# A change to a kernel

A Trainium2 kernel in raw Bass. Each change is traced through the code before it is run; then its result is given, and at the end why.

## The inputs

From the reference program:

~~~python
D_MODEL = 1024
BATCH = 1
SEQ = 512
DEPTH = 1
DEC_BATCH = 8
DEC_SEQ = 8
PAST_LEN = 2048
PAGE_SIZE = 128
MIX_WIDTH = D_MODEL
HEAD_DIM = 64
NSA_HEADS = 8
NSA_KV_HEADS = 2
NSA_GROUP = NSA_HEADS // NSA_KV_HEADS
NSA_WIDTH = NSA_HEADS * HEAD_DIM
KV_WIDTH = NSA_KV_HEADS * HEAD_DIM
CMP_BLOCK = 32
CMP_HIDDEN = 2 * HEAD_DIM
SEL_BLOCK = 64
TOP_N = 16
WINDOW = 512
Q_BLOCK = 128
N_BRANCH = 3
ATTN_SCALE = HEAD_DIM ** -0.5
MLSTM_HEADS = 4
MLSTM_WIDTH = MIX_WIDTH - NSA_WIDTH
MLSTM_DH = MLSTM_WIDTH // MLSTM_HEADS
MLSTM_CONV = 4
MLSTM_CHUNK = 64
D_FF = ((8 * D_MODEL // 3 + 127) // 128) * 128
FFN_CONV = 3
EPS = 1e-6
NEG_INF = -1e30
SEL_PRIORITY = 1e4
IN_SPLITS = (NSA_WIDTH, 2 * KV_WIDTH, 2 * KV_WIDTH, 2 * KV_WIDTH, NSA_HEADS * N_BRANCH,
             MLSTM_WIDTH, MLSTM_WIDTH, MLSTM_WIDTH, MLSTM_HEADS, MLSTM_HEADS)
N_IN = sum(IN_SPLITS)
kernel_name = 'hymba_mlstm_nsa_convffn_step'
~~~

The reference program's inputs, by name, type and shape:

~~~text
x_prompt: float32 [1, 512, 1024]
x_sample: float32 [8, 8, 1024]
cache_cmp: float32 [1, 160, 128, 2, 2, 64]
cache_sel: float32 [1, 160, 128, 2, 2, 64]
state_win: float32 [1, 8, 512, 2, 2, 64]
state_mlstm_C: float32 [1, 8, 4, 128, 128]
state_mlstm_n: float32 [1, 8, 4, 128]
state_mlstm_m: float32 [1, 8, 4]
state_mlstm_conv: float32 [1, 8, 3, 512]
state_ffn_conv: float32 [1, 8, 2, 5632]
page_table: int32 [8, 16]
g_mix: float32 [1, 1024]
w_in: float32 [1, 1024, 2848]
w_out: float32 [1, 1024, 1024]
w_mconv: float32 [1, 4, 512]
b_mconv: float32 [1, 512]
w_mq: float32 [1, 4, 128, 128]
w_mk: float32 [1, 4, 128, 128]
b_ig: float32 [1, 4]
b_fg: float32 [1, 4]
g_mhead: float32 [1, 4, 128]
m_skip: float32 [1, 512]
pe_cmp: float32 [1, 2, 32, 64]
w_cmp1: float32 [1, 2, 2048, 128]
w_cmp2: float32 [1, 2, 128, 64]
g_nsa: float32 [1, 512]
g_ffn: float32 [1, 1024]
w_up: float32 [1, 1024, 5632]
w_fconv: float32 [1, 3, 5632]
w_down: float32 [1, 2816, 1024]
g_final: float32 [1024]
~~~

## The kernel

This version passes the check below. Parts that the changes do not touch are left out, as marked.

~~~python
import concourse.bass as bass
from concourse import mybir
from contextlib import ExitStack
F32 = mybir.dt.float32
I32 = mybir.dt.int32
F32R = mybir.dt.float32r
ALU = mybir.AluOpType
ACT = mybir.ActivationFunctionType
AX = mybir.AxisListType
P = 128
D = 1024
KD = D // P
SEQ = 512
NB, TS = 8, 8
NSMP = NB * TS
T = SEQ + NSMP
# ... lines 17 to 19 left out
NTILE = 5
TROWS = [P] * 4 + [NSMP]
# ... lines 22 to 24 left out
MH = 4
# ... lines 26 to 48 left out
def hybrid_decoder_layer(nc, A, O):
    ctx = ExitStack()
    with ctx:
# ... lines 52 to 57 left out
        def S(name):
            if name not in made:
                made[name] = ctx.enter_context(nc.semaphore(name))
            return made[name]
        banks = ctx.enter_context(nc.psum_tensor("banks", [P, 8, 512], F32))
        ps = [banks[:, i, :] for i in range(8)]
# ... lines 64 to 70 left out
        ident = sb("ident", [P, P])
# ... lines 72 to 79 left out
        small = sb("small", [P, 8])
# ... lines 81 to 89 left out
        ktT, ktT_r = sb2("ktT", [P, 2, T])
# ... lines 91 to 94 left out
        gsig = sb("gsig", [P, NTILE, HEADS * 3])
# ... lines 96 to 98 left out
        c = carve(RC, [("qT", GRP * T), ("Qbd", NB * 64), ("uT", MH * UPW + 152), ("kv", NTILE * 768),
                       ("ucT", MH * T), ("moT", MH * T), ("mv", NTILE * MH * (P + 1))])
# ... lines 101 to 104 left out
        oatt = c["uT"][:, 0:NTILE * 512].rearrange("p (i f) -> p i f", i=NTILE)
        ucT = c["ucT"].rearrange("p (k t) -> p k t", k=MH)
        moT = c["moT"].rearrange("p (k t) -> p k t", k=MH)
        kv = c["kv"].rearrange("p (i f) -> p i f", i=NTILE)
        mv = c["mv"].rearrange("p (i h e) -> p i h e", i=NTILE, h=MH)
        a1 = carve(RA, [("xtok", NTILE * D)])
        xtok = a1["xtok"].rearrange("p (i f) -> p i f", i=NTILE)
        xs = RC[:, 5380:5380 + NTILE * D].rearrange("p (i f) -> p i f", i=NTILE)
        rstd_b, diag = RC[:, 16408:16408 + T], RA[:, 0:640].rearrange("p (i n) -> p i n", i=NTILE)
# ... lines 114 to 117 left out
        ss = sb("ss", [P, 2, NTILE])
# ... lines 119 to 142 left out
        a4 = carve(RA, [("hs", NTILE * MH * (P + 1)), ("vw", NTILE * P), ("rcol", 64), ("s2", 20), ("f1", 20), ("f2", 20),
                        ("f3", 20), ("slc", NB), ("wlb", NB), ("mcg", MH * 27), ("cpo", MH * P)])
        hs = a4["hs"].rearrange("p (i h e) -> p i h e", i=NTILE, h=MH)
        vw = a4["vw"].rearrange("p (i e) -> p i e", i=NTILE)
        rcol = a4["rcol"][:, 0:60].rearrange("p (k i h) -> p k i h", k=3, i=NTILE)
# ... lines 148 to 153 left out
        b4 = carve(RB, [("E", EW + NSMP), ("W", EW + NSMP), ("mqT", T), ("mkT", T), ("mk", NTILE * P), ("Cst", NB * P),
# ... lines 155 to 157 left out
        mk = b4["mk"].rearrange("p (i d) -> p i d", i=NTILE)
# ... lines 159 to 168 left out
        wqk = ktT[:, :, :].rearrange("p s t -> p (s t)")[:, 0:2 * MH * P].rearrange("p (w h e) -> p w h e", w=2, h=MH)
# ... lines 170 to 221 left out
        an = carve(c["kv"], [("sq", 2 * T), ("rms", T), ("rstd", T), ("sqsum", T)])
# ... lines 223 to 246 left out
        gB = ktT[:, :, :].rearrange("p s t -> p (s t)")[:, 0:D]
        sqs = kcT_s
        ssy = sb("ssy", [P, NTILE, KD])
        yrt = ss[:, 0, :]
        ytok = RA[:, 0:NTILE * D].rearrange("p (i f) -> p i f", i=NTILE)
# ... lines 252 to 259 left out
        jobs += [(n, "kv", i) for n in (4, 5, 6) for i in range(5)]
# ... lines 261 to 271 left out
        SPLIT_AT = {slab_first[n - 1] + (2 if jobs[slab_first[n - 1]][1] in ("kv", "mv") else 0): n for n in range(2, 11)}
# ... lines 273 to 285 left out
        CONV_JOB = jobs.index((4, "kv", 0))
# ... lines 287 to 309 left out
        def _(pool):
# ... lines 311 to 313 left out
            g.memset(small[:, 0:1], EPS)
            g.memset(small[:, 2:3], 0.0)
            g.memset(ss[:], 1.0)
            g.memset(small[:, 3:5], 1.0)
            g.memset(ident[:], 0.0)
# ... lines 319 to 321 left out
            g.affine_select(out=ident[:], in_=ident[:], compare_op=ALU.not_equal, fill=1.0, base=0,
# ... lines 323 to 339 left out
            g.affine_select(out=small[:, 4:5], in_=small[:, 4:5], compare_op=ALU.is_ge, fill=0.0, base=-31,
# ... lines 341 to 356 left out
            for i in range(NTILE):
                rows = TROWS[i]
                last = g.tensor_tensor(diag[0:rows, i, 0:rows], ident[0:rows, 0:rows],
                                       ss[0:rows, 1, i:i + 1].to_broadcast([rows, rows]), ALU.mult)
# ... lines 361 to 367 left out
            kv_job = [n for n, j in enumerate(jobs) if j[1] == "kv"][-1]
            pool.wait_ge(S("ev_act"), evac[kv_job][0])
            pool.wait_ge(S("ev_dve"), evac[kv_job][1])
            for br, (op, os) in enumerate((("cmp_p", "cmp_s"), ("sel_p", "sel_s"), ("win_p", None))):
                out_dma(pool, O[op][0, 0].rearrange("(i p) k h d -> p i (k h d)", p=P), kv[:, 0:4, br * 256:br * 256 + 256])
                if os:
                    out_dma(pool, O[os][0].rearrange("b t k h d -> (b t) (k h d)"), kv[0:NSMP, 4, br * 256:br * 256 + 256])
            for b in range(NB):
                out_dma(pool, O["win_s"][0, b, WIN - TS:WIN].rearrange("t k h d -> t (k h d)"),
                        kv[b * TS:(b + 1) * TS, 4, 512:768])
# ... lines 378 to 384 left out
            for b in range(2, NB):
                pool.wait_ge(S("c_packed"), 2 * (b - 1))
                gather(pool_cmp, b % 2, idx[:, b:b + 1])
                if b < 6:
                    i = b - 2
                    for q in range(4):
                        r0_ = 32 * q + 8 * i
                        pool.dma_start(ownp[r0_:r0_ + 8, :].rearrange("r (j d) -> r j d", j=16),
                                       kv[:, i, HD * q:HD * q + HD]).then_inc(S("own_in"), 16)
# ... lines 394 to 414 left out
            for h in range(MH):
# ... lines 416 to 418 left out
                for x in range(2):
                    pool.wait_ge(S("m_p7d"), 5 * h + 3 + x)
                    pool.dma_start(O["C_s"][0, 4 * x:4 * x + 4, h].rearrange("b e d -> e b d"),
                                   Cst[:, 4 * x:4 * x + 4, :]).then_inc(S(f"m_cout{x}"), 16)
                pool.wait_ge(S("m_p7d"), 5 * h + 5)
# ... lines 424 to 477 left out
        def _(act):
# ... lines 479 to 481 left out
            def turned_hi(k):
                act.wait_ge(S("x_turned"), TURNED[k])
                a.activation(xin_hi[:, k, 0:SEQ], ps[RAW_BANK[k % 4]][:, :], ACT.Copy,
                             scale=vcol[:, V_GMIX + k:V_GMIX + k + 1]).then_inc(S("xn_act"), 1)
            act.wait_ge(S("filled"), 1)
            a.activation(small[0:1, 6:7], small[0:1, 3:4], ACT.Sqrt)
# ... lines 488 to 491 left out
            def split_hi(n):
# ... lines 493 to 495 left out
                for k0, m, where in slab_hi[n % 2]:
                    last = a.activation(where, raw[RAW_OF[n]][:, 256 * k0:256 * (k0 + m)], ACT.Copy)
                last.then_inc(S("w_hi"), 1)
            def first_slab_hi(z):
# ... lines 500 to 502 left out
                a.activation(where[:, at], raw[0][:, at], ACT.Copy).then_inc(S("w_hi"), 1)
# ... lines 504 to 508 left out
            a.activation(xin_hi[:, :, SEQ:T], xsmp, ACT.Copy).then_inc(S("xn_act"), 1)
# ... lines 510 to 520 left out
            a.activation(ss[:, 1, :], ss[:, 0, :], ACT.Sqrt, bias=small[:, 0:1], scale=1.0 / D).then_inc(S("act_stat"), 1)
# ... lines 522 to 525 left out
            a.activation(rstd_b[:, 0:SEQ], ps[4][:, :], ACT.Copy)
            a.activation(rstd_b[:, SEQ:T], ps[1][:, 0:NSMP], ACT.Copy).then_inc(S("xn_act"), 1)
            act.wait_ge(S("wg_in"), 4 * 16)
            a.activation(wg_hi, b3["wg"], ACT.Copy).then_inc(S("w_hi"), 1)
            act.wait_ge(S("pool_step"), 3)
            for n, (_, kind, i) in enumerate(jobs):
                rows = TROWS[i]
                by = ss[0:rows, 1, i:i + 1]
                if n == MV_JOB:
                    act.wait_ge(S("rows_moved"), 16)
                if kind in ("kv", "mv") and i % 2:
# ... lines 537 to 540 left out
                elif kind == "kv" and i % 2:
                    at = 256 * (jobs[n][0] - 4)
                    a.activation(kv[0:rows, i, at:at + 256], of_rows(ps[n % 3], i), ACT.Copy, scale=by).then_inc(S("ev_act"), 1)
                elif kind == "mv" and i % 2:
                    h0 = 2 * (jobs[n][0] - 7)
                    a.activation(mv[0:rows, i, h0:h0 + 2, 0:P], of_rows(ps[n % 3], i).rearrange("p (h e) -> p h e", h=2),
                                 ACT.Copy, scale=by).then_inc(S("ev_act"), 1)
# ... lines 548 to 560 left out
                if n == GATE_JOB:
                    act.wait_ge(S("gates_dve"), 1)
                    a.activation(r0, r0, ACT.Exp, scale=-1.0).then_inc(S("act_stat"), 1)
                    act.wait_ge(S("act_stat"), 3)
                    a.activation(r0, r0, ACT.Ln, bias=small[0:MH, 3:4]).then_inc(S("act_stat"), 1)
                if n == GATE_JOB + 5:
                    act.wait_ge(S("gates_dve"), 2)
                    a.activation(frow, r3, ACT.Exp, scale=-1.0)
                    a.activation(r0, r0, ACT.Exp)
                    a.activation(r2[:, 0:NSMP], r2[:, 0:NSMP], ACT.Exp).then_inc(S("m_rows"), 1)
            act.sem_inc(S("c_xa"), 2)
            act.wait_ge(S("cols_made"), 3)
            a.activation(hb[:, 0:1], ps[5][:, 0:1], ACT.Copy)
            a.activation(hb[:, 1:2], ps[5][:, 1:2], ACT.Copy).then_inc(S("c_hid"), 2)
            act.wait_ge(S("c_hid"), 2)
            def turned_cols(b, n):
# ... lines 577 to 579 left out
                a.activation(XT[:, 2 * f:2 * f + 2, :, 32:32 + P], ps[f].rearrange("p (j h n) -> p j h n", j=2, h=2),
                             ACT.Copy).then_inc(S("c_xa"), 1)
            def own_cols():
                for z in range(2):
                    act.wait_ge(S("x_turned"), KD + 4 + z)
                    src = ps[6 + z].rearrange("p (j k h r) -> p j k h r", j=4, k=2, h=2)
                    for kvi in range(2):
                        to = XT[:, 4 * z:4 * z + 4, :, OWN_AT[kvi]:OWN_AT[kvi] + 32]
                        last = a.activation(to, src[:, :, kvi, :, :], ACT.Copy)
                last.then_inc(S("xn_act"), 1)
            def compress_act(b, s, w, between=lambda: None):
                for kvi in range(2):
                    turned_cols(b, 4 * kvi + 1)
                    turned_cols(b, 4 * kvi + 3)
                    if kvi == 0:
                        between()
                    act.wait_ge(S("c_mm"), b * 8 + (4 * kvi + 4 + 4))
                    act.wait_ge(S("c_kc"), b * 2 + (kvi + 1))
                    a.activation(hid[s][kvi][:, 0:w], ps[4 + kvi][:, 0:w], ACT.Silu,
                                 bias=hb[:, kvi:kvi + 1]).then_inc(S("c_hid"), 1)
            with act.Fori(0, NB // 2 - 1) as it:
                for s in range(2):
                    compress_act(it * 2 + s, s, P)
            compress_act(NB - 2, 0, P, own_cols)
            compress_act(NB - 1, 1, P + 32)
            def projected_act(h):
                act.wait_ge(S("m_proj"), h + 1)
                a.activation(mqT[:, 0:SEQ], ps[0][:, :], ACT.Copy)
                a.activation(mkT[:, 0:SEQ], ps[2][:, :], ACT.Copy, scale=KSCALE).then_inc(S("m_proja"), 1)
                a.activation(mk[:, 0:4, :], ps[4][:, :].rearrange("p (i d) -> p i d", i=4), ACT.Copy,
                             scale=KSCALE).then_inc(S("m_proja"), 1)
            def decays(h):
                act.wait_ge(S("m_e"), h + 1)
                for j in range(4):
                    dg = E[:, EOFF[j]:EOFF[j] + P]
                    a.activation(dg, dg, ACT.Exp)
                    if j < 3:
                        a.activation(E[:, EOFF[j] + P:EOFF[j + 1]], ps[3][:, (j + 1) * P:SEQ], ACT.Exp,
                                     bias=rcol[:, 0, j, h:h + 1])
                a.activation(E[0:NSMP, EW:EW + NSMP], E[0:NSMP, EW:EW + NSMP], ACT.Exp).then_inc(S("m_x"), 1)
            def head_squares(h):
                act.wait_ge(S("m_num"), h + 1)
                a.activation(hs[:, 0:3, h, :], ps[5][:, 0:3 * (P + 1)].rearrange("p (i e) -> p i e", i=3), ACT.Copy)\
                    .then_inc(S("m_numd"), 1)
                act.wait_ge(S("m_numd"), 2 * (h + 1))
                for i in range(NTILE):
                    rows = TROWS[i]
                    last = a.activation(W[0:rows, i * P:(i + 1) * P], hs[0:rows, i, h, 0:P], ACT.Square,
                                        accum_out=s2[0:rows, 4 * i + h:4 * i + h + 1])
                last.then_inc(S("m_sq"), 1)
            def head_root(h):
# ... lines 631 to 637 stand in the diff
                if h:
# ... lines 639 to 651 stand in the diff
                    if 5 * p + q >= 2:
                        act.wait_ge(S("s_sc"), 5 * p + q - 1)
                    a.activation(KTb[:, n % 4, :], ps[2 + n % 2], ACT.Copy).then_inc(S("s_kt"), 1)
            def exp_cmp(p):
                act.wait_ge(S("s_cb"), p + 1)
                for b2 in range(2):
                    r = slice(64 * b2, 64 * b2 + 64)
                    last = a.activation(pcd[r, r], ps[7][r, 16:80], ACT.Exp, bias=cols[p % 2][r, 0:1], scale=SCALE,
                                        accum_out=cols[p % 2][r, 1:2])
                last.then_inc(S("s_ce"), 1)
            def exp_sel(p, half):
                if half == 0:
                    act.wait_ge(S("s_bias"), 2 * p + 1)
                c0, c1 = ((0, 1024), (1024, PAST + TS))[half]
                a.activation(Ss[:, c0:c1], Ss[:, c0:c1], ACT.Exp, bias=cols[p % 2][:, 3:4], scale=SCALE,
                             accum_out=cols[p % 2][:, 6 + half:7 + half]).then_inc(S("s_se"), 1)
            def exp_win(p):
                act.wait_ge(S("s_bias"), 2 * p + 2)
                a.activation(Sw, Sw, ACT.Exp, bias=cols[p % 2][:, 2:3], scale=SCALE,
                             accum_out=cols[p % 2][:, 5:6]).then_inc(S("s_we"), 1)
            def weights_act(p, f):
                act.wait_ge(S("s_sT"), 5 * p + f + 1)
                if p:
                    act.wait_ge(S("s_pv"), p)
                a.activation(PT[:, 4 * f:4 * f + 4, :].rearrange("p j r -> p (j r)"), ps[5], ACT.Copy).then_inc(S("s_pta"), 1)
            for p in range(5):
# ... lines 678 to 683 stand in the diff
                    weights_act(p - 1, 1)
                if p < 4:
                    keys(p, 1)
                if p == 0:
                    keys(p, 2)
                if p < 3:
                    exp_cmp(p + 1)
                if 0 < p < 4:
                    keys(p, 2)
                if p:
                    exp_win(p - 1)
                if p == 4:
                    act.wait_ge(S("cmp_dve"), 1)
                    a.activation(Pc, Pc, ACT.Exp).then_inc(S("s_ce"), 1)
                if p:
                    weights_act(p - 1, 3)
                if p < 4:
                    keys(p, 3)
                    keys(p, 4)
                    exp_sel(p, 0)
            def exp_unit(u):
                _, i, _ = UNITS[u]
                n = (i + 1) * P
                act.wait_ge(S("p_max"), u + 1)
                if u == 3:
                    act.wait_ge(S("s_pv"), 4)
                elif u > 3:
                    act.wait_ge(S("p_tr"), u - 3)
                for h in range(KVH):
                    last = a.activation(Pb[u % 4][:, h, 0:n], ps[2 * (u % 2) + h][:, 0:n], ACT.Exp,
                                        bias=cst[:, u % 4, 1, h:h + 1], accum_out=cst[:, u % 4, 2, h:h + 1])
                last.then_inc(S("p_exp"), 1)
            def turned_act(u):
                _, i, _ = UNITS[u]
                n = (i + 1) * P
                act.wait_ge(S("p_tr"), u + 1)
                if u < 2:
                    act.wait_ge(S("s_pv"), 4)
                else:
                    act.wait_ge(S("p_pv"), u - 1)
                a.activation(PTp[:, u % 2, :, 0:n], banks[:, 4:6, 0:n], ACT.Copy).then_inc(S("p_pta"), 1)
            def rows_act(g):
                act.wait_ge(S("p_pv"), 8 * (g + 1))
                a.activation(xnT[:, 4 + g, 0:SEQ], ps[6 + g % 2], ACT.Copy).then_inc(S("p_acc"), 1)
            def out_weights_act(n):
                if n % 4 == 0:
                    act.wait_ge(S(f"slab_in{n // 4}"), WOUT)
                at = slice(1024 * (n % 4), 1024 * (n % 4 + 1))
                a.activation(wohi[n // 4][:, at], ring[:, n // 4, at], ACT.Copy).then_inc(S("wo_hi"), 1)
            def mixed_hi(k):
                if k == 0:
                    act.wait_ge(S("s_sto"), 96 * 4)
                a.activation(mhi[k], xnT[:, k, :], ACT.Copy).then_inc(S("wo_hi"), 1)
# ... lines 737 to 749 left out
            a.activation(small[0:1, 5:6], small[0:1, 3:4], ACT.Sqrt)
            rows_act(GRP - 1)
            act.wait_ge(S("o_turned"), 2)
            a.activation(rms[:, 0:SEQ], ps[6], ACT.Sqrt, bias=small[:, 0:1], scale=1.0 / 512)
            a.activation(rms[:, SEQ:T], ps[7][:, 0:NSMP], ACT.Sqrt, bias=small[:, 0:1], scale=1.0 / 512).then_inc(S("root"), 1)
            for k in range(4, KD):
                act.wait_ge(S("o_mix"), k - 3)
                a.activation(mhi[k], xnT[:, k, :], ACT.Copy).then_inc(S("wo_hi"), 1)
            for n in range(4, 8):
                out_weights_act(n)
            def split_up_act(slot, arrived):
                act.wait_ge(S(f"slab_in{slot}"), arrived)
                for w in range(2):
                    a.activation(whi[slot][:, 2048 * w:2048 * (w + 1)], ring[:, slot, 2048 * w:2048 * (w + 1)],
                                 ACT.Copy).then_inc(S("u_hi"), 1)
            for k in range(KD):
# ... lines 766 to 768 left out
                a.activation(xhi[:, k, :], xT[:, k, :], ACT.Copy, scale=vcol[:, V_GFFN + k:V_GFFN + k + 1]).then_inc(S("xn_hi"), 1)
# ... lines 770 to 773 left out
            a.activation(rms[:, 0:TA], ps[6][:, 0:TA], ACT.Sqrt, bias=small[:, 0:1], scale=1.0 / D)
            a.activation(rms[:, TA:T], ps[7][:, 0:TB], ACT.Sqrt, bias=small[:, 0:1], scale=1.0 / D).then_inc(S("root"), 1)
            def up_act(par, qn, split):
                act.wait_ge(S("u_pad"), qn + 3)
                act.wait_ge(S("u_act"), qn + 1)
                for w, c in ((1, cg), (0, ca)):
                    a.activation(c, pad[:, par, w, 0:FVW], ACT.Copy, scale=fcol[:, par, w, 16:17]).then_inc(S("u_tap"), 1)
# ... lines 781 to 791 left out
            def split_down_act(s, first):
                act.wait_ge(S(f"dn_in{s}"), first)
                for k0, n, where in dhi_runs[s]:
                    a.activation(where, draw[s][:, k0:k0 + n, :].rearrange("p k n -> p (k n)"), ACT.Copy).then_inc(S("d_hi"), 1)
            def act_hi(k):
                act.wait_ge(S("u_act"), k + 2)
                a.activation(ahi[k], actT[:, k, :], ACT.Copy).then_inc(S("a_hi"), 1)
# ... lines 799 to 814 left out
            def squares(s, mn):
                act.wait_ge(S("d_turned"), mn)
                act.wait_ge(S("d_sq"), mn)
                for i in range(NTILE):
                    rows = TROWS[i]
                    src = ps[4 + s][:, i * P:(i + 1) * P] if i < 4 else ps[6 + s][0:rows, 0:P]
                    dst = sqs[:, i, :] if i < 4 else vc_s[0:rows, 0, :]
                    m1 = mn + (-1)
                    last = a.activation(dst, src, ACT.Square, accum_out=ssy[0:rows, i, bass.ds(m1, 1)])
# ... lines 824 to 826 left out
            a.activation(small[0:1, 6:7], small[0:1, 3:4], ACT.Sqrt)
# ... lines 828 to 830 left out
            def last_rows(n, tiles):
                act.wait_ge(S("d_turned"), KD + n)
                act.wait_ge(S("d_sq"), KD + n)
                for i in tiles:
                    rows = TROWS[i]
                    src = ps[5 - n][:, i * P:(i + 1) * P] if i < 4 else ps[7][0:rows, 0:P]
                    dst = sqs[:, i, :] if i < 4 else vc_s[0:rows, 0, :]
                    last = a.activation(dst, src, ACT.Square, accum_out=ssy[0:rows, i, KD - 1:KD])
# ... lines 839 to 841 left out
                a.activation(at, at, ACT.Sqrt, bias=small[:, 0:1], scale=1.0 / D).then_inc(S("root"), 1)
                act.wait_ge(S("y_sum"), 2 * n + 2)
                i = (0, 3)[n]
                a.activation(ytok[:, i, :], ytok[:, i, :], ACT.Copy, scale=yrt[:, i:i + 1]).then_inc(S("y_act"), 1)
# ... lines 846 to 849 left out
        def _(pe):
# ... lines 851 to 853 left out
            t.transpose(ps[0][:, 0:KD], vrows[V_GMIX:V_GMIX + KD, :], ident[0:KD, 0:KD]).then_inc(S("cols_made"), 1)
            pe.wait_ge(S("vec_in"), 16)
            pe.wait_ge(S("wg_in"), 16)
            def turn_tokens(k):
                if k >= 4:
                    pe.wait_ge(S("x_dve"), XRAW[k - 4])
                for i in range(4):
                    last = t.transpose(ps[RAW_BANK[k % 4]][:, i * P:(i + 1) * P], xtok[:, i, k * P:(k + 1) * P], ident[:])
# ... lines 862 to 864 left out
            for q in range(KD):
                last = t.transpose(ps[1][:, q * NSMP:(q + 1) * NSMP], xtok[0:NSMP, 4, q * P:(q + 1) * P],
                                   ident[0:NSMP, 0:NSMP])
# ... lines 868 to 878 left out
            def other_cols():
                pe.wait_ge(S("vec_in"), 14 * 16)
                pe.wait_ge(S("x_dve"), KD + 1)
                t.transpose(ps[7][:, 0:V_ROWS], vrows[0:V_ROWS, :], ident[0:V_ROWS, 0:V_ROWS])
                for k in range(MH):
                    t.transpose(ps[7][:, V_MCS + 24 * k:V_MCS + 24 * k + 24], mcs[0:24, k * P:(k + 1) * P], ident[0:24, 0:24])
                t.transpose(ps[7][:, V_N:V_N + 32], nrows[0:32, :], ident[0:32, 0:32]).then_inc(S("cols_made"), 1)
# ... lines 886 to 889 left out
            for n, (sl, kind, i) in enumerate(jobs):
# ... lines 891 to 905 left out
                for k in range(KD):
# ... lines 907 to 919 left out
                    for z, (w, x) in enumerate(((hi, xh), (hi, xl), (lo, xh))):
                        on = dict(start=(k == 0 and z == 0), stop=(k == KD - 1 and z == 2))
                        if kind in ("kv", "mv"):
# ... lines 923 to 936 left out
                if n == GT_JOB + 1:
                    pe.wait_ge(S("ev_dve"), evac[jobs.index((1, "gates", 0))][1])
                    for r in range(NTILE):
                        last = t.transpose(ps[5][0:TROWS[r], 24 * r:24 * r + 24], gtT[:, r * P:r * P + TROWS[r]], ident[0:24, 0:24])
# ... lines 941 to 944 left out
            def turn(b, n, at_start=False):
# ... lines 946 to 953 left out
                for c2 in range(2):
                    for h in range(2):
                        j = 2 * (2 * f + c2)
                        at = (2 * c2 + h) * P
                        last = t.transpose(ps[f][:, at:at + P], ct[:, h, j:j + 2, :], ident[:])
# ... lines 959 to 974 left out
            def own_turned():
                pe.wait_ge(S("own_in"), 16 * 16)
                pe.wait_ge(S("c_kcd"), 2 + 2 * 6)
                for z in range(2):
                    for j in range(4):
                        last = t.transpose(ps[6 + z][:, j * P:(j + 1) * P], ownp[:, (4 * z + j) * P:(4 * z + j + 1) * P], ident[:])
# ... lines 981 to 1024 left out
                compress_pe(it * 2 + 2, 0)
            compress_pe(NB - 3, 1)
            compress_pe(NB - 2, 0, own_next=True, between=own_turned, checked=lambda: pe.wait_ge(S("xn_act"), KD + 3))
            compress_pe(NB - 1, 1, own=True, last=True)
            pe.wait_ge(S("c_xa"), 2 + 4 * 8)
            pe.wait_ge(S("c_xd"), 2 + 4 * 8)
            pe.wait_ge(S("c_hid"), 2 + 2 * 8)
            pe.wait_ge(S("m_rcol"), 1)
            for k in range(MH):
                last = t.transpose(ps[5][0:27, k * P:(k + 1) * P], mcg[:, k, :], ident[:])
            last.then_inc(S("m_cols"), 1)
            pe.wait_ge(S("c_kcd"), 2 + 2 * 8)
            pe.wait_ge(S("pool_step"), 6)
            pe.wait_ge(S("m_rows"), 1)
            for kind, row in enumerate((irow, frow, r0)):
                for i in range(NTILE):
                    at = (kind * NTILE + i) * MH
                    t.transpose(ps[7][0:TROWS[i], at:at + MH], row[:, i * P:i * P + TROWS[i]], ident[0:MH, 0:MH])
            t.transpose(ps[7][0:NB, 60:64], r2[:, TS - 1:NSMP:TS], ident[0:MH, 0:MH]).then_inc(S("m_cols"), 1)
            def spread(h):
                if h:
                    pe.wait_ge(S("m_x"), h)
                    pe.wait_ge(S("m_projd"), h)
                t.matmul(ps[3][:, :], selh[:, h, :], r1[:, 0:SEQ], start=True, stop=True)
                t.matmul(ps[1][:, 256:256 + 2 * NSMP], selh[:, h, :], r12, start=True, stop=True)\
                    .then_inc(S("m_spread"), 1)
            def project(h):
                if h:
                    pe.wait_ge(S("m_p7d"), 5 * h - 1)
                    pe.wait_ge(S("m_e"), h + 1)
                pe.wait_ge(S("m_uc"), h + 1)
                for w, b in ((0, 0), (1, 2)):
                    t.matmul(ps[b][:, :], wqk[:, w, h, :], ucT[:, h, 0:SEQ], start=True, stop=True)
                    t.matmul(ps[1][:, NSMP * w:NSMP * (w + 1)], wqk[:, w, h, :], ucT[:, h, SEQ:T], start=True, stop=True)
                for i in range(4):
                    t.matmul(ps[4][:, i * P:(i + 1) * P], ucT[:, h, i * P:(i + 1) * P], wqk[:, 1, h, :], start=True, stop=True)
                for r in range(2):
                    last = t.matmul(ps[1][NSMP * r:NSMP * (r + 1), P:2 * P], ucT[:, h, SEQ:T], wqk[:, 1, h, :], start=True, stop=True)
                last.then_inc(S("m_proj"), 1)
            def turn_states(h, x):
                pe.wait_ge(S(f"m_cin{x}"), 16 * (h + 1))
                if 5 * h + x:
                    pe.wait_ge(S("m_p7d"), 5 * h + x)
                else:
                    pe.wait_ge(S("m_rcol"), 3)
                for b in range(4):
                    last = t.transpose(ps[7][:, b * P:(b + 1) * P], Cst[:, 4 * x + b, :], ident[:])
                last.then_inc(S("m_p7"), 1)
            def turn_head(h):
                pe.wait_ge(S("heads_dve"), 2 * h + 2)
# ... lines 1075 to 1080 stand in the diff
            for h in range(MH):
                if h:
                    project(h)
                    turn_head(h - 1)
                turn_states(h, 0)
                pe.wait_ge(S("m_proja"), 2 * h + 1)
                for j in range(4):
                    if j == 2:
                        pe.wait_ge(S("m_proja"), 2 * h + 2)
                    out = (ps[0][:, :], ps[2][:, 0:384], ps[4][:, 0:256], ps[4][:, 256:384])[j]
                    t.matmul(out, mkT[:, j * P:(j + 1) * P], mqT[:, j * P:SEQ], start=True, stop=True)
                pe.wait_ge(S("m_projd"), h + 1)
                t.matmul(ps[4][0:NSMP, 384:384 + NSMP], mkT[:, SEQ:T], mqT[:, SEQ:T], start=True,
                         stop=True).then_inc(S("m_qk"), 1)
# ... lines 1095 to 1100 stand in the diff
                    for j in range(i + 1):
                        at = EOFF[j] + (i - j) * P
                        t.matmul(out, W[:, at:at + P], mv[:, j, h, :], start=(j == 0), stop=(j == i))
                out, odd = (ps[6][NSMP * r:NSMP * (r + 1), P + 1:2 * (P + 1)] for r in range(2))
                t.matmul(out, W[0:NSMP, EW:EW + NSMP], mv[0:NSMP, 4, h, :], start=True, stop=False)
                for b in range(NB):
                    if b == NB // 2:
                        pe.wait_ge(S("m_p7d"), 5 * h + 2)
                    last = t.matmul(out if b % 2 == 0 else odd, Qm[:, b, :], CT[:, b, :], start=(b == 1), stop=(b >= NB - 2))
                last.then_inc(S("m_num"), 1)
                for x in range(2):
                    half = slice(NSMP * x, NSMP * (x + 1))
                    t.matmul(ps[2 * x][:, :], vw[half, 4, :], kbd[half, :, :].rearrange("p b d -> p (b d)"),
                             start=True, stop=True).then_inc(S("m_p7"), 1)
                for i in range(4):
                    t.matmul(ps[7][:, 0:P], vw[:, i, :], mk[:, i, :], start=(i == 0), stop=(i == 3))
                for i in range(4):
                    at = NSMP * (i % 2)
# ... lines 1119 to 1135 stand in the diff
                for b2 in range(2):
                    n, b = 10 * p + 2 * q + b2, 2 * p + b2
                    if n >= 2:
                        pe.wait_ge(S("s_kt"), n - 1)
                    if q == 0:
                        pe.wait_ge(S(f"sel_in{SLOT_OF[b]}"), sel_count[b])
                    if q == 2 and b in LATER_IN:
                        pe.wait_ge(S(LATER_IN[b]), later_count[b])
                    if q == 4 and b2 == 0:
                        pe.wait_ge(S(f"win_in{p % 2}"), 32 * (p // 2 + 1))
                    src, j0 = (slots[SLOT_OF[b]], 4 * q) if q < 4 else (wkv[:, 2 * (p % 2) + b2, :], 0)
                    for j in range(4):
                        last = t.transpose(ps[2 + n % 2][:, j * P:(j + 1) * P],
                                           src[:, (j0 + j) * 256:(j0 + j) * 256 + P], ident[:])
                    last.then_inc(S("s_t"), 1)
            def score(p, q):
                m = 5 * p + q
                pe.wait_ge(S("s_kt"), 2 * m + 2)
                if m >= 2:
                    pe.wait_ge(S("s_ev"), m - 1)
                for b2 in range(2):
                    last = t.matmul(ps[m % 2][batch_rows(b2), :], Qbd[:, 2 * p + b2, :], KTb[:, (2 * m + b2) % 4, :],
                                    start=True, stop=True)
                last.then_inc(S("s_sc"), 1)
            def score_few(p):
                if p:
                    pe.wait_ge(S("s_pc"), p)
                if p > 2:
                    pe.wait_ge(S("s_ptd"), 3 * (p - 2))
                for w in range(2):
                    for b2 in range(2):
                        at = SEQ + (2 * p + b2) * TS
                        t.matmul(ps[7][batch_rows(b2), 8 * w:8 * w + 8], Qbd[:, 2 * p + b2, :], ktT[:, w, at:at + TS],
                                 start=True, stop=True)
                for b2 in range(2):
                    last = t.matmul(ps[7][batch_rows(b2), 16:80], Qbd[:, 2 * p + b2, :], kcT_s[:, p, 64 * b2:64 * b2 + 64],
                                    start=True, stop=True)
                last.then_inc(S("s_cmp"), 1)
            def few_turned(p):
                if p < 4:
                    pe.wait_ge(S("s_pn"), p + 1)
                if p > 2:
                    pe.wait_ge(S("s_ptd"), 3 * (p - 2))
                if p > 1:
                    last = t.transpose(ps[7][0:TS, 256:384], Ss[:, PAST:PAST + TS], ident[:])
                    last = t.transpose(ps[7][0:TS, 384:512], Sw[:, WIN:WIN + TS], ident[:])
                if p < 4:
                    t.matmul(ps[7][:, 0:P], gsum[:], pcd, start=True, stop=True)
                    last = t.transpose(ps[7][:, P:2 * P], pcd, ident[:])
                last.then_inc(S("s_imp"), 1)
            def turn_sel(p, f):
# ... lines 1187 to 1192 left out
                for j in range(4 * f, 4 * f + 4):
                    last = t.transpose(ps[4 + f % 2][:, (j % 4) * P:(j % 4 + 1) * P], Ss[:, j * P:(j + 1) * P], ident[:])
                last.then_inc(S("s_sT"), 1)
            def turn_win(p):
                pe.wait_ge(S("s_we"), p + 1)
                pe.wait_ge(S("s_ptd"), 3 * p + 2)
                for j in range(4):
                    last = t.transpose(ps[4][:, j * P:(j + 1) * P], Sw[:, j * P:(j + 1) * P], ident[:])
# ... lines 1201 to 1230 left out
                            at = (i * GRP + g) * 16
                            last = t.matmul(ps[2 + h][:, at:at + 16], qT[64 * h:64 * h + 64, g, i * P:(i + 1) * P],
                                            kcT_p[64 * h:64 * h + 64, :], start=True, stop=True)
                last.then_inc(S("cmp_pe"), 1)
            def cmp_turned():
                pe.wait_ge(S("cmp_dve"), 2)
                pe.wait_ge(S("s_pta"), 8)
                for i in range(4):
                    last = t.transpose(ps[5][:, i * P:(i + 1) * P], Pc[:, i * P:(i + 1) * P], ident[:])
                last.then_inc(S("cmp_pe"), 1)
            def score_unit(u):
                g, i, w = UNITS[u]
                n = (i + 1) * P
                if u == 0:
                    pe.wait_ge(S("s_ev"), 20)
                elif u == 1:
                    pe.wait_ge(S("cmp_dve"), 1)
                else:
                    pe.wait_ge(S("p_exp"), u - 1)
                for h in range(KVH):
                    r = slice(64 * h, 64 * h + 64)
                    last = t.matmul(ps[2 * (u % 2) + h][:, 0:n], qT[r, g, i * P:(i + 1) * P], ktT[r, w, 0:n], start=True, stop=True)
                last.then_inc(S("p_sc"), 1)
            def turn_unit(u):
                _, i, _ = UNITS[u]
                pe.wait_ge(S("p_scl"), u + 1)
                if u:
                    pe.wait_ge(S("p_pta"), u)
                else:
                    pe.wait_ge(S("s_ptd"), 12)
                    pe.wait_ge(S("cmp_dve"), 3)
                for h in range(KVH):
                    for j in range(i + 1):
                        c0 = slice(j * P, (j + 1) * P)
                        last = t.transpose(ps[4 + h][:, c0], Pb[u % 4][:, h, c0], ident[:])
                last.then_inc(S("p_tr"), 1)
            def value_unit(u):
                g, i, w = UNITS[u]
                out = ps[6 + g % 2]
                if u % 8 == 0:
                    if g == 0:
                        pe.wait_ge(S("s_out"), 4)
                        pe.wait_ge(S("w1_in"), (4 + HEADS) * 16)
                    elif g >= 2:
                        pe.wait_ge(S("p_acc"), g - 1)
                    t.matmul(out, Vbd[:, g * P:(g + 1) * P], PcT, start=True, stop=False, skip_group_check=True)
                pe.wait_ge(S("p_pta"), u + 1)
                for j in range(i + 1):
                    for h in range(KVH):
                        at = 384 + 256 * w + 64 * h
                        last = t.matmul(out[64 * h:64 * h + 64, i * P:(i + 1) * P], kv[:, j, at:at + HD],
# ... lines 1282 to 1291 stand in the diff
                turn_keys(p, 1)
                if p == 0:
                    score(p, 1)
                    few_turned(0)
                    turn_keys(p, 2)
                if p < 3:
                    score_few(p + 1)
                if p:
                    values_sel(p - 1, 0, 4)
                    score(p, 1)
                    turn_keys(p, 2)
                if p:
                    turn_sel(p - 1, 2)
                    turn_sel(p - 1, 3)
                    values_sel(p - 1, 4, 8)
                score(p, 2)
                turn_keys(p, 3)
                if p:
                    values_sel(p - 1, 8, 16)
                    turn_win(p - 1)
                few_turned(p + 1)
                score(p, 3)
                turn_keys(p, 4)
                if p:
                    values_rest(p - 1)
                score(p, 4)
            cmp_scores()
            turn_sel(3, 0)
            turn_sel(3, 1)
            score_unit(0)
            values_sel(3, 0, 4)
            turn_sel(3, 2)
            turn_sel(3, 3)
            values_sel(3, 4, 8)
            turn_win(3)
            few_turned(4)
            values_sel(3, 8, 16)
            score_unit(1)
            cmp_turned()
            values_rest(3)
            def sample_rows():
                pe.wait_ge(S("p_acc"), 3)
                pe.wait_ge(S("s_sto"), 96 * 4)
                for g in range(GRP):
                    for h in range(KVH):
                        at = (h * GRP + g) * HD
                        last = t.matmul(ps[6][64 * h:64 * h + 64, g * NSMP:(g + 1) * NSMP], oatt[0:NSMP, 4, at:at + HD],
                                        ident[0:NSMP, 0:NSMP], start=True, stop=True)
                last.then_inc(S("o_turned"), 1)
            for u in range(2, NU + 4):
# ... lines 1342 to 1384 left out
            def up_pe(slot, sub, par, qn, norm=False, cols=None):
# ... lines 1386 to 1388 left out
                for w in range(2):
                    for k in range(KD):
# ... lines 1391 to 1402 left out
                        if w == norm and k == 7:
                            t.transpose(ps[6][:, 0:38], fin[slot][:, sub * P:(sub + 1) * P], ident[0:38, 0:38])\
# ... lines 1405 to 1413 left out
            def last_cols(qn):
                t.transpose(ps[7][0:36, 0:P], a7["l18"], ident[:]).then_inc(S("u_lT"), 1)
# ... lines 1416 to 1445 left out
            def turn_y(s, mn):
                pe.wait_ge(S("d_add"), mn + 2)
                pe.wait_ge(S("d_out"), mn)
                for i in range(4):
                    t.transpose(ps[4 + s][:, i * P:(i + 1) * P], hst[:, s, i * P:(i + 1) * P], ident[:])
                t.transpose(ps[6 + s][0:NSMP, 0:P], hst[:, s, SEQ:T], ident[:]).then_inc(S("d_turned"), 1)
# ... lines 1452 to 1460 left out
            for z, (out, at) in enumerate(((ps[2][:, 0:UA], slice(0, UA)), (ps[3][:, 0:UB], slice(UA, T)))):
                for k in range(NFF):
                    if z == 0 and k == 8:
                        turn_y(0, KD - 1)
                    if z == 1 and k == 8:
                        pe.wait_ge(S("d_add"), KD + 2)
                        pe.wait_ge(S("d_out"), KD)
                        for i in range(2):
                            last = t.transpose(ps[5][:, i * P:(i + 1) * P], hst[:, 1, i * P:(i + 1) * P], ident[:])
# ... lines 1470 to 1475 left out
            for i in range(2, 4):
                t.transpose(ps[4][:, i * P:(i + 1) * P], hst[:, 1, i * P:(i + 1) * P], ident[:])
            t.transpose(ps[7][0:NSMP, 0:P], hst[:, 1, SEQ:T], ident[:]).then_inc(S("d_turned"), 1)
        @block.vector
        def _(dve):
# ... lines 1481 to 1486 left out
            def other_setup():
# ... lines 1488 to 1491 left out
                link(v.tensor_copy(small[:, 1:2], part[:, 1:2]))
                link(v.tensor_scalar(idx[:], idx[:], 8.0, small[:, 1:2], ALU.mult, ALU.add))
                for z in range(2):
                    v.tensor_scalar(idx2[:, z, :], idx[:], 2.0, float(z), ALU.mult, ALU.add)
                v.tensor_scalar(winmask[:], b1["wrow"].bitcast(I32), small[:, 1:2], NEG, ALU.is_le, ALU.mult)
                v.tensor_scalar(newmask[:], b1["newk"].bitcast(I32), small[:, 1:2], NEG, ALU.is_gt, ALU.mult)
                v.scalar_tensor_tensor(out=gsum[:], in0=b1["mod"].bitcast(I32), scalar=small[:, 1:2], in1=gsum[:],
# ... lines 1499 to 1612 left out
            for n, (_, kind, i) in enumerate(jobs):
                bank, smp = ps[n % 3], ps[3 + n % 2]
                rows = TROWS[i]
                if n == MV_JOB:
                    dve.wait_ge(S("rows_moved"), 16)
                if kind in ("q", "mu", "mo", "gates") or (kind in ("kv", "mv") and i % 2 == 0):
# ... lines 1619 to 1648 left out
                elif kind in ("kv", "mv") and i % 2 == 0:
                    src = of_rows(bank, i)
                    by = ss[0:rows, 1, i:i + 1] if i < 4 else ss[NSMP:P, 1, i:i + 1]
                    if kind == "kv":
                        at = 256 * (jobs[n][0] - 4)
                        v.tensor_scalar(kv[0:rows, i, at:at + 256], src, by, None, ALU.mult).then_inc(S("ev_dve"), 1)
                    else:
                        h0 = 2 * (jobs[n][0] - 7)
                        v.tensor_scalar(mv[0:rows, i, h0:h0 + 2, 0:P], src.rearrange("p (h e) -> p h e", h=2), by, None,
# ... lines 1658 to 1750 left out
            dve.wait_ge(S("m_cols"), 1)
            v.tensor_copy(mco, ps[5][0:27, :]).then_inc(S("m_rcol"), 1)
            dve.wait_ge(S("m_cols"), 2)
            kinds = ps[7][:, 0:60].rearrange("p (k i h) -> p k i h", k=3, i=NTILE)
# ... lines 1755 to 1761 left out
            sh = lambda x: x.rearrange("p (i h) -> p i h", i=NTILE)
# ... lines 1763 to 1786 left out
            for h in range(MH):
# ... lines 1788 to 1795 left out
                v.tensor_copy(slc, ps[1][:, 256 + NSMP + TS - 1:256 + 2 * NSMP:TS]).then_inc(S("m_projd"), 1)
                v.tensor_copy(CT[:, :, P], vcol[:, V_N + h:V_N + 32:MH])
                dve.wait_ge(S("m_p7"), 5 * h + 1)
                v.tensor_copy(CT[:, 0:4, 0:P], ps[7][:, :].rearrange("p (b e) -> p b e", b=4)).then_inc(S("m_p7d"), 1)
# ... lines 1800 to 1803 left out
                dve.wait_ge(S("m_x"), h + 1)
# ... lines 1805 to 1822 left out
                v.tensor_copy(CT[:, 4:8, 0:P], ps[7][:, :].rearrange("p (b e) -> p b e", b=4)).then_inc(S("m_p7d"), 1)
# ... lines 1824 to 1830 left out
                for x in range(2):
# ... lines 1832 to 1836 left out
                    last.then_inc(S("m_p7d"), 1)
# ... lines 1838 to 1851 left out
                v.scalar_tensor_tensor(out=nbh[:, h * P:(h + 1) * P], in0=nbh[:, h * P:(h + 1) * P],
                                       scalar=slcol[:, h:h + 1], in1=ps[7][0:NB, 2 * P:3 * P], op0=ALU.mult,
                                       op1=ALU.add).then_inc(S("m_p7d"), 1)
# ... lines 1855 to 1945 left out
            def cmp_weights():
# ... lines 1947 to 1949 left out
                link(v.tensor_scalar(cm[:, 1, 0:HEADS], cm[:, 1, 0:HEADS], small[:, 4:5], None, ALU.mult))
# ... lines 1951 to 2184 left out
            def last_rows(n, tiles):
# ... lines 2186 to 2200 left out
                for i in ((1,), (2, 4))[n]:
                    rows = TROWS[i]
                    v.tensor_scalar(ytok[0:rows, i, :], ytok[0:rows, i, :], yrt[0:rows, i:i + 1], None,
# ... lines 2204 to 2210 left out
        def _(sp):
# ... lines 2212 to 2272 left out
            for b in range(NB):
                sp.dma_start(vnew[:, b, :, :],
                             kv[b * TS:(b + 1) * TS, 4, 256:768].rearrange("t (w k f) -> t w k f", w=2, k=2)[:, :, 1, :])\
# ... lines 2276 to 2355 left out
            for i in range(NTILE):
# ... lines 2357 to 2359 left out
                sp.dma_start(dst, ytok[0:TROWS[i], i, :]).then_inc(S("rows_moved"), 16)
            sp.wait_ge(S("rows_moved"), (2 + NTILE) * 16)
# ... lines 2362 to 2391 left out
~~~

## The check

Each version is built for the chip and then run in the instruction-level simulator with its race detector on. The run must end, and the outputs must be finite and agree with the reference within bounds. A version can fail by a data race, a semaphore race, a deadlock, NaN or inf, wrong values, a read of memory that it has not written, or a refusal by the build. The simulator fills memory that was never written with NaN and refuses most reads of bytes that still belong to an earlier tile.

## Change 1, to the kernel above

~~~diff
--- before.py
+++ after.py
@@ -631,7 +631,12 @@
                 act.wait_ge(S("heads_dve"), 2 * h + 1)
                 f2h = f2.rearrange("p (i h) -> p i h", i=NTILE)[:, :, h]
                 a.activation(f2h, f2h, ACT.Sqrt, bias=small[:, 0:1], scale=1.0 / P).then_inc(S("root"), 1)
-                a.activation(small[0:1, 6:7], small[0:1, 3:4], ACT.Exp)
+                if h < MH - 1:
+                    a.activation(small[0:1, 6:7], small[0:1, 3:4], ACT.Exp)
+            def new_keys(w):
+                act.wait_ge(S("m_cols"), 3 + w)
+                a.activation(ktT[:, w, 0:SEQ], ps[3 + w], ACT.Copy)
+                a.activation(ktT[:, w, SEQ:T], ps[1][:, NSMP * w:NSMP * (w + 1)], ACT.Copy).then_inc(S("m_proja"), 1)
             projected_act(0)
             decays(0)
             for h in range(MH):
@@ -639,13 +644,11 @@
                     projected_act(h)
                 if h < MH - 1:
                     decays(h + 1)
+                else:
+                    new_keys(0)
                 head_squares(h)
                 head_root(h)
-            act.wait_ge(S("m_cols"), 3)
-            for w in range(2):
-                a.activation(ktT[:, w, 0:SEQ], ps[3 + w], ACT.Copy)
-                last = a.activation(ktT[:, w, SEQ:T], ps[1][:, NSMP * w:NSMP * (w + 1)], ACT.Copy)
-            last.then_inc(S("m_proja"), 1)
+            new_keys(1)
             def keys(p, q):
                 for n in range(10 * p + 2 * q, 10 * p + 2 * q + 2):
                     act.wait_ge(S("s_t"), n + 1)
@@ -678,6 +681,7 @@
                 if p < 4:
                     keys(p, 0)
                 if p == 0:
+                    a.activation(small[0:1, 6:7], small[0:1, 3:4], ACT.Exp)
                     exp_cmp(0)
                 if p:
                     exp_sel(p - 1, 1)
@@ -1075,6 +1079,12 @@
                 for i in range(4):
                     t.transpose(ps[5][:, i * P:(i + 1) * P], hs[:, i, h, 0:P], ident[:])
                 t.transpose(ps[6][:, 258:258 + NSMP], hs[0:NSMP, 4, h, 0:P], ident[0:NSMP, 0:NSMP]).then_inc(S("m_hT"), 1)
+            def turn_new_keys(w):
+                for i in range(NTILE):
+                    rows = TROWS[i]
+                    out = ps[3 + w][:, i * P:(i + 1) * P] if i < 4 else ps[1][:, NSMP * w:NSMP * (w + 1)]
+                    last = t.transpose(out, kv[0:rows, i, 256 + 256 * w:384 + 256 * w], ident[0:rows, 0:rows])
+                last.then_inc(S("m_cols"), 1)
             spread(0)
             pe.wait_ge(S("wqk_in"), 32)
             project(0)
@@ -1095,6 +1105,10 @@
                 turn_states(h, 1)
                 if h < MH - 1:
                     spread(h + 1)
+                if h == MH - 1:
+                    pe.wait_ge(S("m_x"), MH)
+                    pe.wait_ge(S("m_projd"), MH)
+                    turn_new_keys(0)
                 pe.wait_ge(S("m_w"), h + 1)
                 for i in range(4):
                     out = ps[5][:, i * (P + 1):(i + 1) * (P + 1)] if i < 3 else ps[6][:, 0:P + 1]
@@ -1119,17 +1133,9 @@
                     t.matmul(ps[7][at:at + 1, P:2 * P], rcol[:, 2, i, h:h + 1], mk[:, i, :], start=(i < 2), stop=(i >= 2))
                 t.matmul(ps[7][0:NB, 2 * P:3 * P], wlb[0:NSMP, :], mk[0:NSMP, 4, :], start=True,
                          stop=True).then_inc(S("m_p7"), 1)
-            pe.wait_ge(S("m_x"), MH)
-            pe.wait_ge(S("m_projd"), MH)
-            for w in range(2):
-                for i in range(NTILE):
-                    rows = TROWS[i]
-                    out = ps[3 + w][:, i * P:(i + 1) * P] if i < 4 else ps[1][:, NSMP * w:NSMP * (w + 1)]
-                    last = t.transpose(out, kv[0:rows, i, 256 + 256 * w:384 + 256 * w], ident[0:rows, 0:rows])
-            last.then_inc(S("m_cols"), 1)
-            turn_head(MH - 1)
+            turn_new_keys(1)
             pe.wait_ge(S("m_proja"), 2 * MH + 1)
-            pe.wait_ge(S("m_p7d"), 5 * MH)
+            pe.wait_ge(S("m_p7d"), 5 * MH - 1)
             def batch_rows(b2):
                 return slice(64 * b2, 64 * b2 + 64)
             def turn_keys(p, q):
@@ -1282,10 +1288,14 @@
                                         PTp[:, u % 2, h, j * P:(j + 1) * P], start=False, stop=(u % 8 == 7 and j == i),
                                         skip_group_check=True)
                 last.then_inc(S("p_pv"), 1)
+            turn_keys(0, 0)
+            turn_head(MH - 1)
+            pe.wait_ge(S("m_proja"), 2 * MH + 2)
+            pe.wait_ge(S("m_p7d"), 5 * MH)
             score_few(0)
             for p in range(4):
-                turn_keys(p, 0)
                 if p:
+                    turn_keys(p, 0)
                     turn_sel(p - 1, 0)
                     turn_sel(p - 1, 1)
                 score(p, 0)
~~~

### Trace

1. Hunks in order.
 - ACT `head_root`: the dummy `Exp` on `small[0:1, 6:7]` is dropped for h = 3. New `new_keys(w)` waits `m_cols` 3+w, reads `ps[3+w]` and `ps[1][:, 64w:64w+64]`, writes `ktT[:, w, :]`, and increments `m_proja`.
 - ACT loop: `new_keys(0)` runs at h = 3 before `head_squares(3)`; `new_keys(1)` runs after the loop; the old joint copy is gone.
 - ACT p = 0: the dummy `Exp` now comes before `exp_cmp(0)`.
 - PE: `turn_new_keys(w)` writes `ps[3+w]` and a 64-column piece of `ps[1]`, and increments `m_cols`.
 - PE h = 3: waits `m_x` 4 and `m_projd` 4, then `turn_new_keys(0)`.
 - PE tail: `turn_new_keys(1)`, then waits `m_proja` 9 and `m_p7d` 19.
 - PE next phase: `turn_keys(0, 0)`, `turn_head(3)`, waits `m_proja` 10 and `m_p7d` 20, then `score_few(0)`. The p = 0 call in the loop is removed.

2. Counts. `m_cols`: 1 for mcg, 2 for the rows, 3 for keys 0, 4 for keys 1; ACT waits 3 and 4. `m_proja`: two per head gives 8 after `projected_act(3)`, then 9 after `new_keys(0)` and 10 after `new_keys(1)`. The PE waits 7 and 8 inside head 3, then `2 * MH + 1` = 9 and `2 * MH + 2` = 10. Every `m_proja` increment printed is on ACT, in queue order, so no wait is met by a different event.

3. Can head 3 deadlock? The PE waits `m_x` 4, given by `decays(3)` in ACT's h = 2 trip, and `m_projd` 4, which it had already waited for (`m_projd, h + 1`) before the sample product. ACT then gets `m_cols` 3, passes `new_keys(0)`, and enters `head_squares(3)` for `m_num` 4. The PE reaches `m_num` without any ACT step later than `m_x` 4. No cycle in the printed lines. `new_keys(1)` needs `m_cols` 4, issued by the PE right after head 3, and `turn_head(3)` comes later on the PE, so `heads_dve` 8 is not needed for it.

4. Does `new_keys(0)` overwrite weights still in use? `wqk` is the first 1024 floats of flattened `ktT`; `ktT[:, 0, :]` is floats 0..575, covering all of w = 0 and 64 columns of w = 1, head 0. The last readers are the matmuls in `project(3)`. The Trainium skill's TensorE page states that MATMULs complete in program order, and the `m_cols` increment is attached to a later transpose. Closed.

5. Is it safe for `turn_new_keys(0)` to write `ps[3]` and `ps[1]` mid-head? For h = 0..2, `spread(h + 1)` stands at the same point with waits `m_x` h+1 and `m_projd` h+1 and writes those two banks. At h = 3 the counts are 4 and 4. ACT's printed reads of `ps[3]` end in `decays(3)`, before `m_x` 4. No later spread is outstanding. The DVE's own reads of `ps[1]` are mostly left out; its printed `slc` copy carries `m_projd`. No fault is shown here.

6. `turn_new_keys(1)` writes `ps[4][:, 0:512]` and `ps[1][:, 64:128]`. For `ps[4]`, its products feed the DVE before `m_w` 4, which the PE waits for. For `ps[1]`, the question is whether ACT has finished the read of `ps[1][:, 0:64]` made by `new_keys(0)`. That read starts once `m_cols` is 3 and its completion appears first as `m_proja` 9.

7. PE waits between the two transposes groups are followed: after `turn_new_keys(0)` come `pe.wait_ge(S("m_w"), 4)`, fifteen matmuls into `ps[5]`/`ps[6]`, `pe.wait_ge(S("m_p7d"), 17)` at b = 4, the rest into `ps[6]`, then the state products into `ps[0]` and `ps[2]`, then the `ps[7]` products with `m_p7` increments, then `turn_new_keys(1)`. The wait for `m_proja` 9 stands after `turn_new_keys(1)`, not before it.

8. Could a chain through the DVE order them? `m_w` 4 needs the decays (`m_x` 4) and the products; both precede `new_keys(0)` on ACT. `m_p7d` 17 is the copy of `CT[:, 4:8]`, which waits on PE transposes. The next ACT increments that follow `new_keys(0)` are `m_numd`, `m_sq` and `root` of head 3, and all of them need `m_num` 4. `m_num` 4 is incremented by the PE after its last wait (17), so no PE wait before `turn_new_keys(1)` can depend on any of them. The omitted DVE lines also have unchanged counts, so a wait on `m_proja` 8 would not cover 9. The pair is unordered.

9. Is this a conflict although columns 0:64 and 64:128 are disjoint? Both are in bank 1: the read covers all partitions, and the write covers them too, since each transpose of `kv[0:rows, i, ...]` has 128 output rows. The Trainium skill's PSUM page says that TensorE writing and ScalarE reading the same bank and quadrant at once raises `PSUM_COLLISION`, even at disjoint columns, and that guards belong per bank. The kernel itself keeps this discipline: `score_few(3)` writes only `ps[7][.., 0:80]` yet waits `s_ptd` 3, when the earlier turned tails were in 256:512; `project(h)` waits `m_e` before touching columns 0:256 of `ps[1]`, while the spread lies at 256:384.

10. Did the former text have this pair? No: both groups of transposes preceded one `m_cols` increment, and ACT read only afterwards. The split creates the overlap. In practice ACT probably finishes its short copy long before the PE returns to bank 1, but that is timing and not an order.

11. Remaining places. `turn_keys(0, 0)` writes `ps[2]` and `ps[3]`. `ps[3]` was read by `new_keys(0)`, closed by `m_proja` 9. `ps[2]` held the x = 1 state product, whose DVE increment is the fourth of head 3, 15 + 4 = 19, matching `5 * MH - 1`. Closed.

12. `keys(0, 0)` on ACT can now write `KTb` after only `m_p7d` 19, with `turn_head(3)` and the final normaliser update possibly still pending. The placement of `KTb` is left out, so an alias with `hs` or others cannot be judged.

13. `score_few(0)` reads `ktT` samples and writes `ps[7]`: waits `m_proja` 10 and `m_p7d` 20 close both. The dummy `Exp` writes stay on one queue, on a scratch element.

14. Weighing: counts, aliasing of `wqk` and liveness hold up. The one fault shown by the lines is the PE write of `ps[1][:, 64:128]` against ACT's read of `ps[1][:, 0:64]`, unordered on every schedule and first met at the end of head 3. A detector working by bank and by ordering should report it; one looking at bytes or at actual overlap would let it through. The forecast is a data race by PSUM bank conflict.

Verdict before the run: it fails with a data race (chance of passing: 24 in 100).

### Result

The version failed with a data race.

~~~text
PsumBankConflict: PSUM bank conflict (core 0): PE WRITE(banks) and the earlier Activation READ(banks) both use PSUM bank 1, partitions 0-31, and nothing orders them: the earlier instruction is Activation instruction #189 and engine PE is only synchronized with Activation instructions through #187.
Prior Instruction I-823 : ACT Activation out=[dt.float32@ktT_set+512:[[1152, 128], [1, 64]]] in=[dt.float32@banks_set+512:[[4096, 128], [1, 64]], 0, 1, 0] func=ActivationFunctionType.Copy  update:S[m_proja]++1
Current Instruction I-3904 :  PE Matmult out=[dt.float32@banks_set+576:[[4096, 128], [1, 64]]] in=[dt.float32@ident_set:[[128, 64], [1, 64]], dt.float32@RC_set+8964:[[17412, 64], [1, 128]]] start_tensor_calc=True stop_tensor_calc=True is_transpose=True tile_size=(64, 128) tile_position=(0, 0)  update:S[m_cols]++1
~~~

## Trying a fix

Step 9 found it, with steps 6 to 8. The current write at banks+576 is `ps[1][:, 64:128]` in `turn_new_keys(1)`; the prior read, I-823 at +512, is `new_keys(0)`. The PE knows Activation through #187, not #189. `m_proja` 9 must precede the write.

~~~diff
--- before.py
+++ after.py
@@ -1134,6 +1134,6 @@
                 t.matmul(ps[7][0:NB, 2 * P:3 * P], wlb[0:NSMP, :], mk[0:NSMP, 4, :], start=True,
                          stop=True).then_inc(S("m_p7"), 1)
+            pe.wait_ge(S("m_proja"), 2 * MH + 1)
             turn_new_keys(1)
-            pe.wait_ge(S("m_proja"), 2 * MH + 1)
             pe.wait_ge(S("m_p7d"), 5 * MH - 1)
             def batch_rows(b2):
~~~

The ninth `m_proja` increment sits on the ACT read of bank 1, so the write now follows it. ACT needs only `m_cols` 3 for it, given earlier by the PE, so no cycle arises, and `ps[3]` stays covered for `turn_keys(0, 0)`. No count changes. The remaining risk is a second fault hidden so far: `KTb` written after only `m_p7d` 19 may alias memory that head 3 still uses, and its placement is left out. Chance of passing: 77 in 100.

The patched version passed the check.

The patched version passed, so the moved wait orders the two bank 1 accesses, and no later fault showed in the check; it was not run on a chip. The patch cures the fault with no added wait. It gives up only the chance for `turn_new_keys(1)` to run before ACT's `new_keys(0)` has ended; the rest of the change stays. The forecast's alias risk for `KTb` rested on left-out lines, and the pass shows no fault there.

## Why change 1 failed

The deciding rule is the Trainium skill's PSUM page: TensorE writing while ScalarE reads one bank and quadrant collides, even at disjoint columns.

Before the change both groups of transposes shared one `m_cols` increment, and ACT read only after it. A chip could be harmed: an overlap raises `PSUM_COLLISION` and can corrupt the read. Whether the two would overlap in time on a chip was not tried.

The trace in hindsight. The forecast before the first run was right and reached the real cause. Steps 6 to 9 decided it.

Step 3 is false in "The PE reaches `m_num` without any ACT step later than `m_x` 4". In head 3 the PE also waits `m_proja` 7 and 8, which ACT gives in `projected_act(3)`, after `decays(3)`. The last ACT step needed is `m_proja` 8, still before `new_keys(0)`, so no cycle follows.

The result settles step 14's doubt about a detector that looks only at bytes: it works by bank. Steps 5, 6 and 8 rested partly on omitted DVE lines. The placement behind step 12's doubt about `KTb` is still left out, but the check accepted the patched version, which keeps that order.

To carry over. When one transpose-and-copy stage is split in two so that ACT drains the first half while the PE fills the second, list the PSUM banks in which both halves touch the same quadrant, and check that a wait orders the first drain before the PE's next write there, even at disjoint columns.
